# A change to a kernel

A Trainium2 kernel in Tile for eight cores. Each change is traced through the code before it is run; then its result is given, and at the end why.

## The inputs

From the reference program:

~~~python
D_MODEL = 1024
BATCH = 1
SEQ = 256
DEPTH = 2
GRID_W = 64
CTX_LEN = 256
N_MIXERS = 2
N_ATT_LAYERS = (DEPTH + 1) // 2
N_MLSTM_LAYERS = DEPTH // 2
ATT_HEADS = 8
ATT_KV_HEADS = 2
ATT_GROUP = ATT_HEADS // ATT_KV_HEADS
ATT_HEAD_DIM = D_MODEL // ATT_HEADS
ROPE_PAIRS_PER_AXIS = ATT_HEAD_DIM // 4
ROPE_THETA = 10000.0
Q_BLOCK = 128
MLSTM_HEADS = 4
MLSTM_V_DIM = D_MODEL // MLSTM_HEADS
MLSTM_QK_DIM = MLSTM_V_DIM // 2
MLSTM_CONV_W = 3
MLSTM_CHUNK = 64
D_FF = 2816
N_MOD = 9
DEEPNORM_ALPHA = (2.0 * DEPTH) ** 0.25
DEEPNORM_BETA = (8.0 * DEPTH) ** -0.25
LN_EPS = 1e-5
RMS_EPS = 1e-6
kernel_name = "hybrid_gqa_mlstm_macaron_dit"
_drawn_inputs = setup_float32
def setup_float32(seed: int = 0) -> dict:
    key = jax.random.key(0)
    ks = jax.random.split(key, 24)
    D = D_MODEL
    HQK = MLSTM_HEADS * MLSTM_QK_DIM
    HV = MLSTM_HEADS * MLSTM_V_DIM
    att_cols = (ATT_HEADS + 2 * ATT_KV_HEADS) * ATT_HEAD_DIM
    ml_cols = 2 * HQK + HV + D + 4 * MLSTM_HEADS
    def nrm(k, shape, scale):
        return jax.random.normal(k, shape, jnp.float32) * scale
    forget_b = jnp.linspace(3.0, 6.0, MLSTM_HEADS, dtype=jnp.float32)
    gnoise = nrm(ks[15], (N_MLSTM_LAYERS, 4, MLSTM_HEADS), 0.1)
    gate_b = gnoise + jnp.stack([jnp.zeros_like(forget_b), forget_b, jnp.zeros_like(forget_b), forget_b], axis=0)[None]
    return {
        "x": nrm(ks[0], (BATCH, SEQ, D), 1.0),
        "c": nrm(ks[1], (BATCH, D), 1.0),
        "ctx": nrm(ks[2], (BATCH, CTX_LEN, D), 1.0),
        "c_ctx": nrm(ks[3], (D,), 1.0),
        "ada_w": nrm(ks[4], (DEPTH, D, N_MOD * D), 0.5 * D ** -0.5),
        "ada_b": nrm(ks[5], (DEPTH, N_MOD * D), 0.02),
        "ln_g": 1.0 + nrm(ks[6], (DEPTH, 3, D), 0.02),
        "ln_b": nrm(ks[7], (DEPTH, 3, D), 0.02),
        "ffn_w_in": nrm(ks[8], (DEPTH, 2, D, 2 * D_FF), D ** -0.5),
        "ffn_w_out": nrm(ks[9], (DEPTH, 2, D_FF, D), DEEPNORM_BETA * D_FF ** -0.5),
        "att_w_in": nrm(ks[10], (N_ATT_LAYERS, D, att_cols), D ** -0.5),
        "att_q_gain": 1.0 + nrm(ks[11], (N_ATT_LAYERS, ATT_HEAD_DIM), 0.02),
        "att_k_gain": 1.0 + nrm(ks[12], (N_ATT_LAYERS, ATT_HEAD_DIM), 0.02),
        "att_w_out": nrm(ks[13], (N_ATT_LAYERS, D, D), DEEPNORM_BETA * D ** -0.5),
        "ml_w_in": nrm(ks[14], (N_MLSTM_LAYERS, D, ml_cols), D ** -0.5),
        "ml_gate_b": gate_b.reshape(N_MLSTM_LAYERS, 4 * MLSTM_HEADS),
        "ml_conv_w": nrm(ks[16], (N_MLSTM_LAYERS, MLSTM_CONV_W, 2 * HQK), MLSTM_CONV_W ** -0.5),
        "ml_conv_b": nrm(ks[17], (N_MLSTM_LAYERS, 2 * HQK), 0.02),
        "ml_norm_g": 1.0 + nrm(ks[18], (N_MLSTM_LAYERS, D), 0.02),
        "ml_w_out": nrm(ks[19], (N_MLSTM_LAYERS, D, D), DEEPNORM_BETA * D ** -0.5),
    }
def setup_float32(seed=0):
    import zlib
    import numpy as np
    out = dict(_drawn_inputs(seed))
    spreads = {}
    factors = {'ctx': 3.983,
     'ada_b': 6.562,
     'att_q_gain': 23.268,
     'att_k_gain': 28.307,
     'ml_conv_b': 8.0,
     'ml_norm_g': 47.761}
    for name, (base, spread) in spreads.items():
        noise = np.random.default_rng([zlib.crc32(name.encode()), seed]).standard_normal(out[name].shape)
        drawn = base * np.exp(spread * noise) if base else spread * noise
        out[name] = __import__('jax').numpy.asarray(drawn.astype(out[name].dtype))
    for name, factor in factors.items():
        out[name] = (out[name] * factor).astype(out[name].dtype)
    return out
def setup_inputs():
    return {k: jnp.asarray(v).astype(jnp.bfloat16) for k, v in setup_float32(0).items()}
~~~

## The kernel

This version passes the check below. Parts that the changes do not touch are left out, as marked.

~~~python
import numpy as np
from concourse import bass, mybir
BF = mybir.dt.bfloat16
F32 = mybir.dt.float32
I32 = mybir.dt.int32
A = mybir.AluOpType
AF = mybir.ActivationFunctionType
AX = mybir.AxisListType.X
RG = [list(range(8))]
D = 1024
DFF = 2816
FS = 352
ALPHA = 4.0 ** 0.25
LN_EPS = 1e-5
RMS_EPS = 1e-6
BIG = 1e30
RSQRT_MAGIC = float(0x5F3759DF)
def input_shard_spec():
    return {}
def _tables():
    p = np.arange(128)
    s, t = p[:, None], p[None, :]
# ... lines 23 to 41 left out
class _Clock:
    def __init__(self):
        self.t = 0.0
        self.flags = {}
    def flag(self, name, delay):
        self.flags[name] = self.t + delay
    def run(self, gens):
        state = []
        for g in gens:
            state.append([g, None, 0.0, 0.0, 1, 0.0])
        live = [s for s in state if self._step(s, self.t)]
        while live:
            ready = []
            for s in live:
                if s[1] is not None:
                    if s[1] not in self.flags:
                        continue
                    s[2] = max(s[2], self.flags[s[1]])
                    s[3] = s[2]
                    s[1] = None
                    self._resume(s)
                    if s[1] is not None:
                        continue
                ready.append(s)
            ready = [s for s in ready if s[0] is not None]
            live = [s for s in live if s[0] is not None]
            if not ready:
                if not live:
                    break
                continue
            now = [s for s in ready if s[2] <= self.t]
            if now:
                s = min(now, key=lambda s: (s[4], s[3]))
            else:
                s = min(ready, key=lambda s: (s[2], s[4]))
            self.t = max(self.t, s[2]) + s[5]
            if not self._step(s, self.t):
                live.remove(s)
    def _resume(self, s):
        self._step(s, s[2])
    def _step(self, s, t):
# ... lines 83 to 87 left out
        if isinstance(y, str):
            s[1] = y
            s[2] = t
            return True
        urgency, cost, delay = y
        s[2] = t + delay
        if delay > 0 or s[4] != urgency:
            s[3] = s[2]
        s[4], s[5] = urgency, cost
        return True
def kernel(tc, ins, outs):
    nc = tc.nc
    V, S, T, G = nc.vector, nc.scalar, nc.tensor, nc.gpsimd
    consts_np, head_np = _tables()
    consts_d = nc.inline_tensor(consts_np, name="consts_tab")
    head_d = nc.inline_tensor(head_np, name="head_tab")
    pid = nc.sync.partition_id()
    pair = pid // 2
    quad = pid // 4
    other = pair * 4 + 1 - pid
    clk = _Clock()
    w = tc.sbuf_pool(name="w", bufs=1)
    act = tc.sbuf_pool(name="act", bufs=1)
    mid = tc.sbuf_pool(name="mid", bufs=2)
    ps = tc.psum_pool(name="ps", bufs=1)
    with w as w, act as act, mid as mid, ps as ps:
        def bank(tag, bufs, dt=F32, n=512):
            return ps.tile([128, n], dt, tag=tag, bufs=bufs, name=tag)
        loads = []
        def ld(out, in_, gap=3):
            i = nc.sync.dma_start(out=out, in_=in_)
            loads.append(i)
            if gap and len(loads) > gap:
                tc.add_manual_dep(i.ins, loads[-1 - gap].ins.name,
                                  mybir.DependencyInfo(mybir.DependencyClass.Sync, mybir.DependencyReason.DATA),
                                  reason="bounded outstanding loads")
            return i
        rowsA = w.tile([19, 128], BF, name="rowsA")
        ld(rowsA[0:8], ins["c"][0].rearrange("(k q) -> k q", q=128), 0)
        ld(rowsA[8:16], ins["c_ctx"][:].rearrange("(k q) -> k q", q=128), 0)
        adaw0 = w.tile([128, 8, 384], BF, name="adaw0")
        adaw1 = w.tile([128, 8, 768], BF, tag="ada", name="adaw1")
        adaw2 = w.tile([128, 8, 1152], BF, tag="ada", name="adaw2")
        ld(adaw0[:], ins["ada_w"][0][:, bass.ds(pid * 384, 384)].rearrange("(k p) c -> p k c", p=128), 0)
        ld(rowsA[16:19], ins["ada_b"][0][bass.ds(pid * 384, 384)].rearrange("(j q) -> j q", q=128), 0)
        xin = w.tile([128, 4, D], BF, tag="early", name="xin")
        ld(xin[:, 0:2], ins["ctx"][0].rearrange("(b p) d -> p b d", p=128), 0)
        win = [[None] * 2 for _ in range(2)]
        wout = [[None] * 2 for _ in range(2)]
        def load_win(layer, n):
            wi = w.tile([128, 8, 2, FS], BF, tag="win", bufs=3, name=f"win{layer}{n}")
            win[layer][n] = wi
            for h in range(2):
                ld(wi[:, :, h, :],
                   ins["ffn_w_in"][layer, n][:, bass.ds(pid * FS + h * DFF, FS)].rearrange("(k p) c -> p k c", p=128))
        def load_wout(layer, n):
            wo = w.tile([128, 3, D], BF, tag="wout", bufs=3, name=f"wout{layer}{n}")
            wout[layer][n] = wo
            src = ins["ffn_w_out"][layer, n]
            ld(wo[:, 0:2], src[bass.ds(pid * FS, 256), :].rearrange("(c p) d -> p c d", p=128))
            ld(wo[0:96, 2], src[bass.ds(pid * FS + 256, 96), :])
        load_win(0, 0)
        ld(xin[:, 2:4], ins["x"][0].rearrange("(b p) d -> p b d", p=128))
        load_wout(0, 0)
        xown = w.tile([32, 2, D], BF, name="xown")
        ld(xown[:, 0], ins["ctx"][0][bass.ds(pid * 32, 32), :])
        ld(xown[:, 1], ins["x"][0][bass.ds(pid * 32, 32), :])
        rowsB = w.tile([96, 128], BF, name="rowsB")
        ld(rowsB[0:48], ins["ln_g"][:].rearrange("l n (k q) -> (l n k) q", q=128))
        ld(rowsB[48:96], ins["ln_b"][:].rearrange("l n (k q) -> (l n k) q", q=128))
        rowsC = w.tile([24, 128], BF, name="rowsC")
        ld(rowsC[0:6], ins["ada_b"][0][bass.ds(pid * 768 + 3072, 768)].rearrange("(j q) -> j q", q=128))
        ld(rowsC[6:15], ins["ada_b"][1][bass.ds(pid * 1152, 1152)].rearrange("(j q) -> j q", q=128))
        for h in range(2):
            ld(adaw1[:, 4 * h:4 * h + 4],
               ins["ada_w"][0][512 * h:512 * h + 512, bass.ds(pid * 768 + 3072, 768)].rearrange("(k p) c -> p k c", p=128))
        watt = w.tile([128, 8, 384], BF, name="watt")
        aw = ins["att_w_in"][0]
        for i, off in enumerate([pid * 128, quad * 128 + 1024, quad * 128 + 1280]):
            ld(watt[:, :, i * 128:(i + 1) * 128], aw[:, bass.ds(off, 128)].rearrange("(k p) c -> p k c", p=128))
        gains = w.tile([128, 2, 128], BF, name="gains")
        ld(gains[:, 0], ins["att_q_gain"][0].partition_broadcast(128))
        ld(gains[:, 1], ins["att_k_gain"][0].partition_broadcast(128))
        cst = w.tile([128, 10, 128], F32, name="cst")
        ld(cst[:], consts_d[:].rearrange("p (a b) -> p a b", a=10))
        watto = w.tile([128, D], BF, name="watto")
        ld(watto[:], ins["att_w_out"][0][bass.ds(pid * 128, 128), :])
        load_win(0, 1)
        load_wout(0, 1)
        for h in range(4):
            ld(adaw2[:, 2 * h:2 * h + 2],
               ins["ada_w"][1][256 * h:256 * h + 256, bass.ds(pid * 1152, 1152)].rearrange("(k p) c -> p k c", p=128))
        for j in range(3):
            ld(rowsC[15 + 2 * j:17 + 2 * j],
               ins["ml_conv_w"][0][j].rearrange("(h q) -> h q", h=2)[:, bass.ds(pair * 128, 128)])
        ld(rowsC[21:23], ins["ml_conv_b"][0].rearrange("(h q) -> h q", h=2)[:, bass.ds(pair * 128, 128)])
        ld(rowsC[23:24], ins["ml_norm_g"][0:1, bass.ds(pid * 128, 128)])
        load_win(1, 0)
        load_wout(1, 0)
        mw = ins["ml_w_in"][0]
        wv = w.tile([128, 8, 272], BF, name="wv")
        ld(wv[:, :, 0:128], mw[:, bass.ds(pid * 128 + 1024, 128)].rearrange("(k p) c -> p k c", p=128))
        ld(wv[:, :, 128:256], mw[:, bass.ds(other * 128 + 1024, 128)].rearrange("(k p) c -> p k c", p=128))
        ld(wv[:, :, 256:272], mw[:, 3072:3088].rearrange("(k p) c -> p k c", p=128))
        wqko = w.tile([128, 8, 3, 128], BF, name="wqko")
        for i, off in enumerate([pair * 128, pair * 128 + 512, pid * 128 + 2048]):
            ld(wqko[:, :, i], mw[:, bass.ds(off, 128)].rearrange("(k p) c -> p k c", p=128))
        gateb = w.tile([128, 16], BF, name="gateb")
        ld(gateb[:], ins["ml_gate_b"][0].partition_broadcast(128))
        headm = w.tile([128, 16], F32, name="headm")
        ld(headm[:], head_d[bass.ds(pid, 1), :].rearrange("a b -> (a b)").partition_broadcast(128))
        wmlo = w.tile([128, D], BF, name="wmlo")
        ld(wmlo[:], ins["ml_w_out"][0][bass.ds(pid * 128, 128), :])
        load_win(1, 1)
        load_wout(1, 1)
        ident = w.tile([128, 128], BF, name="ident")
        G.memset(ident[:], 1.0)
        G.affine_select(out=ident[:], in_=ident[:], compare_op=A.is_equal, fill=0.0, base=0,
                        pattern=[[-1, 128]], channel_multiplier=1)
        onesm = w.tile([128, 128], BF, name="onesm")
        V.memset(onesm[:], 1.0 / D)
        zeros = w.tile([128, 512], F32, name="zeros")
        V.memset(zeros[:], 0.0)
        onesf = w.tile([128, 128], F32, name="onesf")
        V.memset(onesf[:], 1.0)
        def rsqrt(v, shape, tag, iters, fill=()):
            fill = list(fill)
            y = mid.tile(shape, F32, tag=tag + "y", name=tag + "y")
            t = mid.tile(shape, F32, tag=tag + "t", name=tag + "t")
            V.tensor_scalar(y[:].bitcast(I32), v.bitcast(I32), -0.5, RSQRT_MAGIC - float(1 << 22), A.mult, A.add)
            for _ in range(iters):
                V.tensor_tensor(t[:], y[:], y[:], A.mult)
                if fill:
                    fill.pop(0)()
                V.tensor_tensor(t[:], t[:], v, A.mult)
                if fill:
                    fill.pop(0)()
                V.scalar_tensor_tensor(y[:], t[:], 1.5, y[:], A.subtract, A.mult)
            for f in fill:
                f()
            return y
        def exchange(dst, src, stream, **pat):
            with tc.collective(replica_groups=RG, shared_outs=[dst], sems=1, stream=stream) as cc:
                (recv,) = cc.sems
                inc = cc.remote_dma_broadcast_einops(dst, src, remote_sem=recv, **pat)
                cc.wait_inc(recv, inc, acquire=[dst])
        cs = w.tile([128, 8, 2], BF, name="cs")
        vecA = w.tile([128, 19], F32, name="vecA")
        vecC = w.tile([128, 24], F32, name="vecC")
        def cond():
            pt = bank("tp", 1, BF, 1024)
            T.transpose(pt[:, 0:19], rowsA[:], ident[0:19, 0:19])
            V.tensor_copy(vecA[:], pt[:, 0:19])
            sil = w.tile([128, 16], F32, name="sil")
            S.activation(sil[:], vecA[:, 0:16], AF.Tanh, scale=0.5)
            V.scalar_tensor_tensor(sil[:], sil[:], 1.0, vecA[:, 0:16], A.add, A.mult)
            V.tensor_scalar(cs[:, :, 1], sil[:, 0:8], 0.5, None, A.mult)
            V.tensor_scalar(cs[:, :, 0], sil[:, 8:16], 0.5, None, A.mult)
        parts = []
        def ada_part(n, wt, vec, lo, name):
            pm = bank("sm", 2)
            pmv = pm[:, 0:2 * n].rearrange("p (m s) -> p m s", s=2)
            for j in range(n):
                if j % 3 == 0:
                    yield 2, 0.8, 0
                for k in range(8):
                    T.matmul(pmv[:, j], lhsT=wt[:, k, j * 128:(j + 1) * 128], rhs=cs[:, k], start=(k == 0), stop=(k == 7))
            snd = w.tile([128, n, 2], F32, name="mods" + name)
            V.tensor_tensor(snd[:], pmv, vec.unsqueeze(2).to_broadcast([128, n, 2]), A.add)
            rcv = w.tile([128, n, 8, 2], F32, name="modr" + name)
            exchange(rcv[:].rearrange("p m d s -> p (m d s)").rearrange("p (r f) -> p r f", r=8),
                     snd[:].rearrange("p m s -> p (m s)"), "m", repeat="R p f -> S p R f")
            parts.append((lo, lo + n, rcv))
        def mod(layer, m, s):
            j = layer * 9 + m
            for lo, hi, t in parts:
                if lo <= j < hi:
                    return t[:, j - lo, :, s]
            raise KeyError(j)
        def gate_vec(layer, m, coef, s):
            g = w.tile([128, 8], F32, name=f"gate{layer}{m}{s}")
            V.tensor_scalar(g[:], mod(layer, m, s), coef, None, A.mult)
            return g
        hs = [w.tile([128, 2, 8, 32], BF, name=f"hs{s}") for s in range(2)]
        sc0 = w.tile([128, 8, 2], F32, name="sc0")
        xm = [None, None]
        def residual(s, ha):
            G.tensor_copy(hs[s][:, 0], ha)
            G.tensor_tensor(hs[s][:, 1], ha, hs[s][:, 0], A.subtract)
        def turn(s):
            pts = []
            for half in range(2):
                pt = bank("tp", 1, BF, 1024) if (s, half) == (1, 1) else bank("mm", 3, BF, 1024)
                for d4 in range(4):
                    d = half * 4 + d4
                    for b in range(2):
                        T.transpose(pt[:, d4 * 256 + b * 128:d4 * 256 + b * 128 + 128],
                                    xin[:, 2 * s + b, d * 128:(d + 1) * 128], ident[:])
                pts.append(pt)
            return pts
        def initial(s, pts):
            modA = parts[0][2]
            x = act.tile([128, 8, 8, 32], BF, tag=f"xm{s}", name=f"xm{s}")
            for half in range(2):
                for d4 in range(4):
                    d = half * 4 + d4
                    o = x[:, :, d, :]
                    i = pts[half][:, d4 * 256:(d4 + 1) * 256].rearrange("p (r t) -> p r t", r=8)
                    if d % 2 == 0:
                        S.activation(o, i, AF.Identity, scale=sc0[:, d, s:s + 1], bias=modA[:, 0, d, s:s + 1])
                    else:
                        V.tensor_scalar(o, i, sc0[:, d, s:s + 1], modA[:, 0, d, s:s + 1], A.mult, A.add)
            xm[s] = x
        def own(s):
            pt = bank("tp", 1, BF, 1024)
            for d in range(8):
                T.transpose(pt[:, d * 32:(d + 1) * 32], xown[:, s, d * 128:(d + 1) * 128], ident[0:32, 0:32])
            ha = mid.tile([128, 8, 32], F32, tag="ha", name="ha")
            V.tensor_scalar(ha[:], pt[:, 0:256].rearrange("p (d t) -> p d t", d=8), ALPHA, None, A.mult)
            residual(s, ha[:])
        lnv = w.tile([128, 96], F32, name="lnv")
        lna = w.tile([128, 96], F32, name="lna")
        def vectors():
            pt = bank("tp", 1, BF, 1024)
            T.transpose(pt[:, 0:96], rowsB[:], ident[0:96, 0:96])
            V.tensor_copy(lnv[:], pt[:, 0:96])
            V.tensor_scalar(lna[:], lnv[:], ALPHA, None, A.mult)
        def vectors_c(lo, hi):
            pt = bank("tp", 1, BF, 1024)
            T.transpose(pt[:, 0:hi], rowsC[0:hi], ident[0:hi, 0:hi])
            V.tensor_copy(vecC[:, lo:hi], pt[:, lo:hi])
        def ln_g(l, n, t):
            return t[:, (l * 3 + n) * 8:(l * 3 + n) * 8 + 8]
        def ln_b(l, n, t):
            return t[:, 48 + (l * 3 + n) * 8:48 + (l * 3 + n) * 8 + 8]
        def prep_next(s, l, n, l2, m2):
            g1 = w.tile([128, 8], F32, name=f"g1_{l}{n}{s}")
            b1 = w.tile([128, 8], F32, name=f"b1_{l}{n}{s}")
            V.scalar_tensor_tensor(g1[:], mod(l2, m2 + 1, s), 1.0, ln_g(l, n, lnv), A.add, A.mult)
            V.scalar_tensor_tensor(b1[:], mod(l2, m2 + 1, s), 1.0, ln_b(l, n, lnv), A.add, A.mult)
            V.tensor_tensor(b1[:], b1[:], mod(l2, m2, s), A.add)
            return g1[:], b1[:]
        def project_out(s, lhs, rhs, gate):
            snd = act.tile([128, 8, 8, 32], BF, tag=f"snd{s}", name=f"snd{s}")
            n = len(lhs)
            py = {}
            def mm(d, ks):
                if d % 2 == 0 and 0 in ks:
                    py[d // 2] = bank("y", 2)
                for k in ks:
                    T.matmul(py[d // 2][:, (d % 2) * 256:(d % 2 + 1) * 256], lhsT=lhs[k][:, d * 128:(d + 1) * 128],
                             rhs=rhs[k], start=(k == 0), stop=(k == n - 1))
            def out(dp):
                for i in range(2):
                    d = dp * 2 + i
                    src = py[dp][:, i * 256:(i + 1) * 256].rearrange("p (r t) -> p r t", r=8)
                    if i == 0:
                        S.activation(snd[:, :, d, :], src, AF.Copy, scale=gate[:, d:d + 1])
                    else:
                        V.tensor_scalar(snd[:, :, d, :], src, gate[:, d:d + 1], None, A.mult)
            every = list(range(n))
            yield 1, 0.12 * (2 * n - 2), 0
            mm(0, every[:-1])
            mm(2, every[:-1])
            yield 1, 0.12 * (2 * n + 2), 0
            mm(0, every[-1:])
            mm(1, every)
            out(0)
            mm(2, every[-1:])
            mm(3, every)
            out(1)
            for dp in range(2, 4):
                yield 1, 0.12 * 2 * n, 0
                mm(2 * dp, every)
                mm(2 * dp + 1, every)
                out(dp)
            rcv = act.tile([128, 8, 256], BF, tag=f"rcv{s}", name=f"rcv{s}")
            exchange(rcv[:], snd[:].rearrange("p s d t -> p s (d t)"), s, rearrange="R p S f -> S p R f")
            rc[s] = rcv
        rc = [None, None]
        def bt(ap):
            return ap.unsqueeze(1).to_broadcast([128, 8, 32])
        def bd(ap):
            return ap.unsqueeze(2).to_broadcast([128, 8, 32])
        def norm(s, l, n, g1, b1, last=False, keep=True):
            rcv = rc[s]
            yield 0, 1.1, 3.1
            pz = bank("sm", 2)
            for i in range(2):
                T.matmul(pz[:, 0:256], lhsT=ident[:], rhs=hs[s][:, i], start=(i == 0), stop=False)
            for r in range(8):
                T.matmul(pz[:, 0:256], lhsT=ident[:], rhs=rcv[:, r], start=False, stop=(r == 7))
            z = mid.tile([128, 2, 8, 32], BF, tag="z", name="z")
            pzv = pz[:, 0:256].rearrange("p (d t) -> p d t", d=8)
            with tc.high_priority():
                S.activation(z[:, 1], pzv, AF.Square, scale=0.5 ** 0.5)
                V.tensor_copy(z[:, 0], pzv)
            yield 0, 0.3, 0.6
            pst = pz[:, 256:320]
            for d in range(8):
                T.matmul(pst, lhsT=onesm[:], rhs=z[:, :, d, :], start=(d == 0), stop=(d == 7))
            mean, e2 = pst[:, 0:32], pst[:, 32:64]
            with tc.high_priority():
                v = mid.tile([128, 32], F32, tag="v", name="v")
                mc = mid.tile([128, 32], F32, tag="mc", name="mc")
                zc = mid.tile([128, 8, 32], F32, tag="zc", name="zc")
                zg = mid.tile([128, 8, 32], F32, tag="zg", name="zg")
                V.tensor_copy(mc[:], mean)
                V.scalar_tensor_tensor(v[:], mc[:], 0.5, mc[:], A.mult, A.mult)
                V.tensor_tensor(v[:], e2, v[:], A.subtract)
                V.tensor_scalar(v[:], v[:], 0.0, 0.5 * LN_EPS, A.max, A.add)
                y = rsqrt(v[:], [128, 32], "ln", 2, [
                    lambda: V.tensor_tensor(zc[:], pzv, bt(mc[:]), A.subtract),
                    lambda: V.tensor_tensor(zg[:], zc[:], bd(g1), A.mult)])
                V.tensor_tensor(zg[:], zg[:], bt(y[:]), A.mult)
                xo = act.tile([128, 8, 32], BF, tag=f"xo{s}", name=f"xo{s}")
                V.tensor_tensor(xo[:], zg[:], bd(b1), A.add)
                if last:
                    fin.append(xo)
                    return
                x = act.tile([128, 8, 8, 32], BF, tag=f"xm{s}", name=f"xm{s}")
                exchange(x[:].rearrange("p r d t -> p r (d t)"), xo[:].rearrange("p d t -> p (d t)"), s,
                         repeat="R p f -> S p R f")
            if keep:
                ha = mid.tile([128, 8, 32], F32, tag="ha", name="ha")
                G.tensor_tensor(ha[:], zc[:], bt(y[:]), A.mult)
                G.tensor_tensor(ha[:], ha[:], bd(ln_g(l, n, lna)), A.mult)
                G.tensor_tensor(ha[:], ha[:], bd(ln_b(l, n, lna)), A.add)
                residual(s, ha[:])
            xm[s] = x
        fin = []
        def ffn(s, l, n, gate, delay):
            wi, wo = win[l][n], wout[l][n]
            a = []
            for f in range(3):
                fw = 128 if f < 2 else 96
                pu = []
                for part in range(2):
                    yield 1, 0.96, delay
                    delay = 0
                    p = bank("mm", 3)
                    for k in range(8):
                        T.matmul(p[0:fw, 0:256], lhsT=wi[:, k, part, f * 128:f * 128 + fw],
                                 rhs=xm[s][:, :, k, :], start=(k == 0), stop=(k == 7))
                    pu.append(p)
                    if part == 0:
                        th = mid.tile([128, 256], F32, tag="th", name="th")
                        S.activation(th[0:fw], p[0:fw, 0:256], AF.Tanh, scale=0.5)
                        V.scalar_tensor_tensor(th[0:fw], th[0:fw], 1.0, p[0:fw, 0:256], A.add, A.mult)
                g = act.tile([128, 256], BF, tag=f"a{f}{s}", name=f"a{f}{s}")
                V.tensor_tensor(g[0:fw], th[0:fw], pu[1][0:fw, 0:256], A.mult)
                a.append(g[0:fw])
            yield from project_out(s, [wo[:, 0], wo[:, 1], wo[0:96, 2]], a, gate)
        kT = w.tile([128, 4, 128], BF, name="kT")
        vA = w.tile([128, 4, 128], BF, name="vA")
        qT = w.tile([128, 4, 128], BF, name="qT")
        ropes = w.tile([128, 2, 2, 256], F32, name="ropes")
        gainf = w.tile([128, 2, 128], F32, name="gainf")
        def att_tables():
            G.tensor_copy(gainf[:], gains[:])
            sw = gainf[:].rearrange("p i (a h j) -> p i a h j", a=2, h=2)
            for b in range(2):
                for i in range(2):
                    G.tensor_tensor(ropes[:, b, 0, i * 128:(i + 1) * 128], cst[:, 6 + b], gainf[:, i], A.mult)
                    sv = cst[:, 8 + b].rearrange("p (a h j) -> p a h j", a=2, h=2)
                    ov = ropes[:, b, 1, i * 128:(i + 1) * 128].rearrange("p (a h j) -> p a h j", a=2, h=2)
                    for hh in range(2):
                        G.tensor_tensor(ov[:, :, hh], sv[:, :, hh], sw[:, i, :, 1 - hh], A.mult)
        def by_token(s):
            x = act.tile([128, 2, 8, 128], BF, tag="xt", name="xt")
            for b in range(2):
                i = xm[s][:, 4 * b:4 * b + 4].rearrange("p r d t -> p d r t")
                o = x[:, b].rearrange("p d (r t) -> p d r t", r=4)
                V.tensor_copy(o[:, 0:4], i[:, 0:4])
                S.copy(o[:, 4:8], i[:, 4:8])
            return x
        def att_qkv(s, delay):
            xt = by_token(s)
            ss = mid.tile([128, 4], F32, tag="ass", name="ass")
            rot = mid.tile([128, 2, 256], F32, tag="rot", name="rot")
            r2 = mid.tile([128, 256], F32, tag="r2", name="r2")
            for b in range(2):
                blk = 2 * s + b
                yield 1, 1.4, delay + 0.8
                delay = -0.8
                pq = bank("mm", 3)
                for k in range(8):
                    T.matmul(pq[:, 0:384], lhsT=xt[:, b, k], rhs=watt[:, k], start=(k == 0), stop=(k == 7))
                sq = mid.tile([128, 128], F32, tag="asq", name="asq")
                for i in range(2):
                    S.activation(sq[:], pq[:, i * 128:(i + 1) * 128], AF.Square, accum_out=ss[:, 2 * b + i:2 * b + i + 1])
                S.copy(vA[:, blk], pq[:, 256:384])
                if s == 0:
                    V.tensor_tensor(rot[:, b], pq[:, 0:256], gainf[:].rearrange("p i f -> p (i f)"), A.mult)
                else:
                    V.tensor_tensor(rot[:, b], pq[:, 0:256], ropes[:, b, 0], A.mult)
                    sv = pq[:, 0:256].rearrange("p (a h j) -> p a h j", h=2, j=32)
# ... lines 485 to 490 left out
            qk = mid.tile([128, 4, 128], BF, tag="qk", name="qk")
            for j in range(4):
                src = rot[:, j // 2, (j % 2) * 128:(j % 2 + 1) * 128]
                if j % 2 == 0:
                    V.tensor_scalar(qk[:, j], src, r[:, j:j + 1], None, A.mult)
                else:
                    S.activation(qk[:, j], src, AF.Copy, scale=r[:, j:j + 1])
            yield 0, 0.4, 4.2
            pt = bank("tp", 1, BF, 1024)
            for i in range(2):
                for b in range(2):
                    T.transpose(pt[:, (2 * i + b) * 128:(2 * i + b + 1) * 128], qk[:, 2 * b + i], ident[:])
            V.tensor_copy(qT[:, 2 * s:2 * s + 2], pt[:, 0:256].rearrange("p (b t) -> p b t", b=2))
            S.copy(kT[:, 2 * s:2 * s + 2], pt[:, 256:512].rearrange("p (b t) -> p b t", b=2))
        def att_mix(s):
            nk = 2 if s == 0 else 4
            scale = 128.0 ** -0.5
            pT = mid.tile([128, 4, 256], BF, tag="pT", name="pT")
            pes = []
            yield 0, 0.5, 0.5
            for b in range(2):
# ... lines 512 to 514 left out
                mx = mid.tile([128, 3], F32, tag="mx", name="mx")
                V.tensor_reduce(mx[:, 0:1], pscore[:, 0:nk * 128], AX, A.max)
                V.tensor_scalar(mx[:, 0:1], mx[:, 0:1], -scale, None, A.mult)
                pe = mid.tile([128, 512], BF, tag="pe", name="pe")
# ... lines 519 to 534 left out
            o = act.tile([128, 256], BF, tag="attn_o", name="attn_o")
# ... lines 536 to 538 left out
        qM = w.tile([128, 256], BF, name="qM")
        kM = w.tile([128, 4, 128], BF, name="kM")
        vM = w.tile([128, 4, 258], BF, name="vM")
        V.memset(vM[:, :, 256:258], 1.0)
        late = w.tile([128, 2048], F32, tag="early", name="late")
        og = late[:, 1792:2048]
        gts = w.tile([128, 4, 4], F32, name="gts")
        gbh = w.tile([128, 16], F32, name="gbh")
        def conv_silu(src, j, out):
            c = mid.tile([128, 256], F32, tag="cv", name="cv")
            V.tensor_scalar(c[:], src, vecC[:, 17 + j:18 + j], vecC[:, 21 + j:22 + j], A.mult, A.add)
            V.scalar_tensor_tensor(c[:, 1:256], src[:, 0:255], vecC[:, 15 + j:16 + j], c[:, 1:256], A.mult, A.add)
            V.scalar_tensor_tensor(c[:, 0:255], src[:, 1:256], vecC[:, 19 + j:20 + j], c[:, 0:255], A.mult, A.add)
            th = mid.tile([128, 256], F32, tag="th", name="th")
            S.activation(th[:], c[:], AF.Tanh, scale=0.5)
            V.scalar_tensor_tensor(out, th[:], 1.0, c[:], A.add, A.mult)
        def ml_proj(s, delay):
            x = xm[s]
            xt = by_token(s)
            for b in range(2):
                yield 1, 1.1, delay + 0.8
                delay = -0.8
                pv = bank("mm", 3)
                for k in range(8):
                    T.matmul(pv[:, 0:272], lhsT=xt[:, b, k], rhs=wv[:, k], start=(k == 0), stop=(k == 7))
                gg = mid.tile([128, 16], F32, tag="gg", name="gg")
                V.tensor_tensor(gg[:], pv[:, 256:272], gateb[:], A.add)
                V.tensor_tensor(gg[:], gg[:], headm[:], A.mult)
                V.tensor_reduce(gts[:, :, 2 * s + b:2 * s + b + 1], gg[:].rearrange("p (g h) -> p g h", g=4), AX, A.add)
                S.copy(vM[:, 2 * s + b, 0:256], pv[:, 0:256])
            yield 1, 0.96, 0
            pk = bank("mm", 3)
            for k in range(8):
                T.matmul(pk[:, 0:256], lhsT=wqko[:, k, 1], rhs=x[:, :, k, :], start=(k == 0), stop=(k == 7))
            conv_silu(pk[:, 0:256], 1, kM[:, 2 * s:2 * s + 2].rearrange("p b t -> p (b t)"))
            if s == 1:
                yield 1, 0.96, 0
                pq = bank("mm", 3)
                for k in range(8):
                    T.matmul(pq[:, 0:256], lhsT=wqko[:, k, 0], rhs=x[:, :, k, :], start=(k == 0), stop=(k == 7))
                conv_silu(pq[:, 0:256], 0, qM[:])
                yield 1, 0.96, 0
                po = bank("mm", 3)
                for k in range(8):
                    T.matmul(po[:, 0:256], lhsT=wqko[:, k, 2], rhs=x[:, :, k, :], start=(k == 0), stop=(k == 7))
                S.activation(og, po[:, 0:256], AF.Tanh, scale=0.5)
        ORD = ([0, 1, 2, 3], [1, 0, 3, 2])
        def ml_mix():
            lf = w.tile([128, 2, 4], F32, name="lf")
            ig = w.tile([128, 2, 4], F32, name="ig")
            z = w.tile([128, 2, 4], F32, name="lfz")
# ... lines 590 to 595 left out
            S.activation(z[:], z[:], AF.Ln, bias=onesf[:, 0:1])
            V.scalar_tensor_tensor(lf[:], lf[:], 0.0, z[:], A.min, A.subtract)
            pre = w.tile([128, 2, 4], F32, name="pre")
            V.memset(pre[:, :, 0:1], 0.0)
            for j in range(1, 4):
                V.tensor_tensor(pre[:, :, j:j + 1], pre[:, :, j - 1:j], lf[:, :, j - 1:j], A.add)
            pF = bank("sm", 2)
            for di in range(2):
                T.matmul(pF[:, di * 4:di * 4 + 4], lhsT=cst[:, 2 + di], rhs=lf[:, di], start=True, stop=False)
                T.matmul(pF[:, di * 4:di * 4 + 4], lhsT=onesf[:], rhs=pre[:, di], start=False, stop=True)
            Fc = w.tile([128, 2, 4], F32, name="Fc")
            V.tensor_copy(Fc[:], pF[:, 0:8].rearrange("p (a b) -> p a b", a=2))
            gs = w.tile([128, 2, 4], F32, name="gs")
            V.tensor_tensor(gs[:], ig[:], Fc[:], A.subtract)
            M = []
            for di in range(2):
                pg = bank("mm", 3)
                for j in range(4):
                    dg = mid.tile([128, 128], F32, tag="dg", name="dg")
# ... lines 615 to 618 left out
                if di == 1:
                    mr = late[:, 1024:1280]
                    V.tensor_copy(mr, m[:, 511:255:-1])
                    M.append(mr)
                else:
                    M.append(m[:, 256:512])
            pM = bank("sm", 2)
            for di in range(2):
                for tb in range(2):
                    T.matmul(pM[:, di * 2 + tb:di * 2 + tb + 1], lhsT=M[di][0:1, tb * 128:(tb + 1) * 128],
                             rhs=onesf[0:1, 0:1], start=True, stop=True)
            fl = w.tile([128, 2, 2], F32, name="fl")
            for di in range(2):
                for tb in range(2):
                    j = ORD[di].index(2 + tb)
                    V.tensor_tensor(fl[:, di, tb:tb + 1], Fc[:, di, j:j + 1], pM[:, di * 2 + tb:di * 2 + tb + 1], A.add)
            S.activation(fl[:], fl[:], AF.Exp, scale=-1.0)
            dm = late[:, 1280:1792].rearrange("p (a b t) -> p a b t", a=2, b=2)
            for di in range(2):
                for tb in range(2):
                    V.tensor_tensor(dm[:, di, tb], M[di][:, tb * 128:(tb + 1) * 128], cst[:, 4 + di], A.add)
            P = [[None] * 4 for _ in range(2)]
            sscale = 0.25 * 128.0 ** -0.5
            for b in range(4):
                pS = bank("mm", 3)
                T.matmul(pS[:, 0:256], lhsT=kM[:, b], rhs=qM[:], start=True, stop=True)
                for di in range(2):
                    j = ORD[di].index(b)
                    wt = mid.tile([128, 256], F32, tag="wt", name="wt")
                    pp = w.tile([128, 256], BF, name=f"P{di}{b}")
                    bias = gs[:, di, j:j + 1]
                    if b < 2:
                        lo, hi = 0, 256
                        S.activation(wt[:], M[di], AF.Exp, scale=-1.0, bias=bias)
                    else:
                        tb = b - 2
                        S.activation(wt[:, tb * 128:(tb + 1) * 128], dm[:, di, tb], AF.Exp, scale=-1.0, bias=bias)
                        lo, hi = tb * 128, tb * 128 + 128
                        if (di == 0 and tb == 0) or (di == 1 and tb == 1):
                            ob = 1 - tb
                            S.activation(wt[:, ob * 128:(ob + 1) * 128], M[di][:, ob * 128:(ob + 1) * 128], AF.Exp,
                                         scale=-1.0, bias=bias)
                            lo, hi = 0, 256
                    V.scalar_tensor_tensor(pp[:, lo:hi], pS[:, lo:hi], sscale, wt[:, lo:hi], A.mult, A.mult)
                    P[di][b] = pp
            hh = w.tile([128, 2, 256], F32, name="hh")
            for tb in range(2):
                den = mid.tile([128, 2], F32, tag="den", name="den")
                ph = []
                for di in range(2):
                    p = bank("mm", 3)
                    blocks = [0, 1, 2 + tb] + ([2] if (di == 0 and tb == 1) else []) + (
                        [3] if (di == 1 and tb == 0) else [])
                    for i, b in enumerate(blocks):
                        T.matmul(p[:, 0:257], lhsT=P[di][b][:, tb * 128:(tb + 1) * 128], rhs=vM[:, b, 0:257],
                                 start=(i == 0), stop=(i == len(blocks) - 1))
                    S.activation(den[:, di:di + 1], p[:, 256:257], AF.Abs)
                    ph.append(p)
# ... lines 677 to 680 left out
            mv = w.tile([128, 2, 2], F32, name="mv")
            for tb in range(2):
                bs = mid.tile([128, 6], F32, tag="bs", name="bs")
                V.bn_stats(bs[:], hh[:, tb])
                V.bn_aggr(mv[:, tb], bs[:])
            vv = w.tile([128, 2], F32, name="vv")
            V.tensor_scalar(vv[:], mv[:, :, 1], LN_EPS, 0.5, A.add, A.mult)
            r = rsqrt(vv[:], [128, 2], "rml", 2)
            pt = bank("tp", 1, BF, 1024)
            for tb in range(2):
                hn = mid.tile([128, 128], BF, tag="hn", name="hn")
                V.tensor_scalar(hn[:], hh[:, tb, 0:128], mv[:, tb, 0:1], r[:, tb:tb + 1], A.subtract, A.mult)
                T.transpose(pt[:, tb * 128:(tb + 1) * 128], hn[:], ident[:])
            V.tensor_scalar(og, og, 1.0, vecC[:, 23:24], A.add, A.mult)
            o = act.tile([128, 256], BF, tag="ml_o", name="ml_o")
            V.tensor_tensor(o[:], pt[:, 0:256], og, A.mult)
            return o
        def ctx():
            pts = turn(0)
            yield "modA"
            initial(0, pts)
            yield from ffn(0, 0, 0, gate_vec(0, 2, 0.25, 0), 1.5)
            own(0)
            yield "modB"
            yield from norm(0, 0, 0, *prep_next(0, 0, 0, 0, 3))
            yield from att_qkv(0, 6.0)
            clk.flag("ctx_kv", 0.0)
            yield from att_mix(0)
            yield from project_out(0, [watto[:]], [att_o[0][:]], gate_vec(0, 5, 1.0, 0))
            yield from norm(0, 0, 1, *prep_next(0, 0, 1, 0, 6))
            yield from ffn(0, 0, 1, gate_vec(0, 8, 0.25, 0), 6.0)
            yield "modC"
            yield from norm(0, 0, 2, *prep_next(0, 0, 2, 1, 0))
            yield from ffn(0, 1, 0, gate_vec(1, 2, 0.25, 0), 6.0)
            yield from norm(0, 1, 0, *prep_next(0, 1, 0, 1, 3), keep=False)
            yield from ml_proj(0, 6.0)
            clk.flag("ctx_ml", 0.0)
        def lat():
            pts = turn(1)
            yield "modA"
            initial(1, pts)
            yield from ffn(1, 0, 0, gate_vec(0, 2, 0.25, 1), 3.0)
            own(1)
            yield "modB"
            yield from norm(1, 0, 0, *prep_next(1, 0, 0, 0, 3))
            yield from att_qkv(1, 6.0)
            yield "ctx_kv"
            yield from att_mix(1)
            yield from project_out(1, [watto[:]], [att_o[1][:]], gate_vec(0, 5, 1.0, 1))
            yield from norm(1, 0, 1, *prep_next(1, 0, 1, 0, 6))
            yield from ffn(1, 0, 1, gate_vec(0, 8, 0.25, 1), 6.0)
            yield "modC"
            yield from norm(1, 0, 2, *prep_next(1, 0, 2, 1, 0))
            yield from ffn(1, 1, 0, gate_vec(1, 2, 0.25, 1), 6.0)
            yield from norm(1, 1, 0, *prep_next(1, 1, 0, 1, 3))
            yield from ml_proj(1, 6.0)
            yield "ctx_ml"
            yield 1, 8.0, 0
            o = ml_mix()
            yield from project_out(1, [wmlo[:]], [o[:]], gate_vec(1, 5, 0.5, 1))
            yield from norm(1, 1, 1, *prep_next(1, 1, 1, 1, 6))
            yield from ffn(1, 1, 1, gate_vec(1, 8, 0.25, 1), 6.0)
            yield from norm(1, 1, 2, ln_g(1, 2, lnv), ln_b(1, 2, lnv), last=True)
        def ada():
            cond()
            yield from ada_part(3, adaw0, vecA[:, 16:19], 0, "A")
            V.tensor_scalar(sc0[:], parts[0][2][:, 1], 1.0, None, A.add)
            clk.flag("modA", 3.0)
            yield 2, 0.1, 6.0
            vectors()
            vectors_c(0, 15)
            yield from ada_part(6, adaw1, vecC[:, 0:6], 3, "B")
            clk.flag("modB", 0.0)
            att_tables()
            yield 2, 0.1, 16.0
            yield from ada_part(9, adaw2, vecC[:, 6:15], 9, "C")
            clk.flag("modC", 0.0)
            vectors_c(15, 24)
        with tc.manual_schedule(engines={mybir.EngineType.PE}):
            clk.run([ada(), ctx(), lat()])
            pt = bank("tp", 1, BF, 1024)
            for d in range(8):
                T.transpose(pt[0:32, d * 128:(d + 1) * 128], fin[0][:, d, :], ident[:])
        fo = w.tile([32, D], BF, name="fo")
        V.tensor_copy(fo[:], pt[0:32, :])
        fall = w.tile([32, 8, D], BF, tag="ada", name="fall")
        exchange(fall[:], fo[:], 1, repeat="R p f -> S p R f")
        nc.sync.dma_start(out=outs[0][0].rearrange("(r t) d -> t r d", r=8), in_=fall[:])
~~~

## The check

Each version is built for the chip and then run in the instruction-level simulator with its race detector on. The run must end, and the outputs must be finite and agree with the reference within bounds. A version can fail by a data race, a semaphore race, a deadlock, NaN or inf, wrong values, a read of memory that it has not written, or a refusal by the build. The simulator fills memory that was never written with NaN and refuses most reads of bytes that still belong to an earlier tile. Tile gives a tile its slot at its first write; tiles of one tag take their slots in the order in which the code first writes them, while other ready work may be reordered; a deadlock over slots is found when the kernel is built. The race detector takes semaphore waits and drains, with what follows from them, as order. Queue order serves between TensorE's matmuls and transposes, except in the row-tile case below; on another engine it does not order a compute instruction's write after an earlier compute instruction's read, whatever the distance. It also counts as data races, when nothing orders them, two engines on one PSUM bank and 32-partition quadrant, reads included; two matmuls from different row tiles of one tiling mode into one bank and quadrant; and two Pool instructions in which different Q7 cores both read or both write the same 16 partitions, the cores being counted from each operand's start partition. A wait on an engine's compute instruction covers its earlier compute instructions. Most reads of SBUF or PSUM bytes last written under another tensor's name are refused, padding included.

## Change 1, to the kernel above

~~~diff
--- before.py
+++ after.py
@@ -114,24 +114,27 @@
         def bank(tag, bufs, dt=F32, n=512):
             return ps.tile([128, n], dt, tag=tag, bufs=bufs, name=tag)
         loads = []
+        started = 0
         def ld(out, in_, gap=3):
             i = nc.sync.dma_start(out=out, in_=in_)
             loads.append(i)
-            if gap and len(loads) > gap:
+            if gap and len(loads) > gap + started + 3:
                 tc.add_manual_dep(i.ins, loads[-1 - gap].ins.name,
                                   mybir.DependencyInfo(mybir.DependencyClass.Sync, mybir.DependencyReason.DATA),
                                   reason="bounded outstanding loads")
             return i
-        rowsA = w.tile([19, 128], BF, name="rowsA")
-        ld(rowsA[0:8], ins["c"][0].rearrange("(k q) -> k q", q=128), 0)
-        ld(rowsA[8:16], ins["c_ctx"][:].rearrange("(k q) -> k q", q=128), 0)
+        rowsA = w.tile([16, 128], BF, name="rowsA")
+        nc.scalar.dma_start(out=rowsA[0:8], in_=ins["c"][0].rearrange("(k q) -> k q", q=128))
+        nc.scalar.dma_start(out=rowsA[8:16], in_=ins["c_ctx"][:].rearrange("(k q) -> k q", q=128))
         adaw0 = w.tile([128, 8, 384], BF, name="adaw0")
         adaw1 = w.tile([128, 8, 768], BF, tag="ada", name="adaw1")
         adaw2 = w.tile([128, 8, 1152], BF, tag="ada", name="adaw2")
         ld(adaw0[:], ins["ada_w"][0][:, bass.ds(pid * 384, 384)].rearrange("(k p) c -> p k c", p=128), 0)
-        ld(rowsA[16:19], ins["ada_b"][0][bass.ds(pid * 384, 384)].rearrange("(j q) -> j q", q=128), 0)
+        rowsA2 = w.tile([3, 128], BF, name="rowsA2")
+        ld(rowsA2[:], ins["ada_b"][0][bass.ds(pid * 384, 384)].rearrange("(j q) -> j q", q=128), 0)
         xin = w.tile([128, 4, D], BF, tag="early", name="xin")
         ld(xin[:, 0:2], ins["ctx"][0].rearrange("(b p) d -> p b d", p=128), 0)
+        started = len(loads)
         win = [[None] * 2 for _ in range(2)]
         wout = [[None] * 2 for _ in range(2)]
         def load_win(layer, n):
@@ -236,20 +239,24 @@
         vecC = w.tile([128, 24], F32, name="vecC")
         def cond():
             pt = bank("tp", 1, BF, 1024)
-            T.transpose(pt[:, 0:19], rowsA[:], ident[0:19, 0:19])
-            V.tensor_copy(vecA[:], pt[:, 0:19])
+            T.transpose(pt[:, 0:16], rowsA[:], ident[0:16, 0:16])
+            V.tensor_copy(vecA[:, 0:16], pt[:, 0:16])
             sil = w.tile([128, 16], F32, name="sil")
             S.activation(sil[:], vecA[:, 0:16], AF.Tanh, scale=0.5)
             V.scalar_tensor_tensor(sil[:], sil[:], 1.0, vecA[:, 0:16], A.add, A.mult)
             V.tensor_scalar(cs[:, :, 1], sil[:, 0:8], 0.5, None, A.mult)
             V.tensor_scalar(cs[:, :, 0], sil[:, 8:16], 0.5, None, A.mult)
+            pt = bank("tp", 1, BF, 1024)
+            T.transpose(pt[:, 0:3], rowsA2[:], ident[0:3, 0:3])
+            V.tensor_copy(vecA[:, 16:19], pt[:, 0:3])
         parts = []
-        def ada_part(n, wt, vec, lo, name):
+        def ada_part(n, wt, vec, lo, name, delay):
             pm = bank("sm", 2)
             pmv = pm[:, 0:2 * n].rearrange("p (m s) -> p m s", s=2)
             for j in range(n):
                 if j % 3 == 0:
-                    yield 2, 0.8, 0
+                    yield 0, 0.8, delay
+                    delay = 0
                 for k in range(8):
                     T.matmul(pmv[:, j], lhsT=wt[:, k, j * 128:(j + 1) * 128], rhs=cs[:, k], start=(k == 0), stop=(k == 7))
             snd = w.tile([128, n, 2], F32, name="mods" + name)
@@ -277,7 +284,7 @@
         def turn(s):
             pts = []
             for half in range(2):
-                pt = bank("tp", 1, BF, 1024) if (s, half) == (1, 1) else bank("mm", 3, BF, 1024)
+                pt = bank("y", 2, BF, 1024)
                 for d4 in range(4):
                     d = half * 4 + d4
                     for b in range(2):
@@ -333,7 +340,7 @@
             py = {}
             def mm(d, ks):
                 if d % 2 == 0 and 0 in ks:
-                    py[d // 2] = bank("y", 2)
+                    py[d // 2] = bank("mm", 3) if d == 4 else bank("y", 2)
                 for k in ks:
                     T.matmul(py[d // 2][:, (d % 2) * 256:(d % 2 + 1) * 256], lhsT=lhs[k][:, d * 128:(d + 1) * 128],
                              rhs=rhs[k], start=(k == 0), stop=(k == n - 1))
@@ -346,19 +353,12 @@
                     else:
                         V.tensor_scalar(snd[:, :, d, :], src, gate[:, d:d + 1], None, A.mult)
             every = list(range(n))
-            yield 1, 0.12 * (2 * n - 2), 0
-            mm(0, every[:-1])
-            mm(2, every[:-1])
-            yield 1, 0.12 * (2 * n + 2), 0
-            mm(0, every[-1:])
-            mm(1, every)
-            out(0)
-            mm(2, every[-1:])
-            mm(3, every)
-            out(1)
-            for dp in range(2, 4):
-                yield 1, 0.12 * 2 * n, 0
-                mm(2 * dp, every)
+            yield 1, 0.12 * (3 * n - 3), 0
+            for d in (0, 2, 4):
+                mm(d, every[:-1])
+            for dp in range(4):
+                yield 1, 0.12 * (n + 1 if dp < 3 else 2 * n), 0
+                mm(2 * dp, every[-1:] if dp < 3 else every)
                 mm(2 * dp + 1, every)
                 out(dp)
             rcv = act.tile([128, 8, 256], BF, tag=f"rcv{s}", name=f"rcv{s}")
@@ -389,15 +389,13 @@
             mean, e2 = pst[:, 0:32], pst[:, 32:64]
             with tc.high_priority():
                 v = mid.tile([128, 32], F32, tag="v", name="v")
-                mc = mid.tile([128, 32], F32, tag="mc", name="mc")
                 zc = mid.tile([128, 8, 32], F32, tag="zc", name="zc")
                 zg = mid.tile([128, 8, 32], F32, tag="zg", name="zg")
-                V.tensor_copy(mc[:], mean)
-                V.scalar_tensor_tensor(v[:], mc[:], 0.5, mc[:], A.mult, A.mult)
+                V.scalar_tensor_tensor(v[:], mean, 0.5, mean, A.mult, A.mult)
                 V.tensor_tensor(v[:], e2, v[:], A.subtract)
                 V.tensor_scalar(v[:], v[:], 0.0, 0.5 * LN_EPS, A.max, A.add)
                 y = rsqrt(v[:], [128, 32], "ln", 2, [
-                    lambda: V.tensor_tensor(zc[:], pzv, bt(mc[:]), A.subtract),
+                    lambda: V.tensor_tensor(zc[:], pzv, bt(mean), A.subtract),
                     lambda: V.tensor_tensor(zg[:], zc[:], bd(g1), A.mult)])
                 V.tensor_tensor(zg[:], zg[:], bt(y[:]), A.mult)
                 xo = act.tile([128, 8, 32], BF, tag=f"xo{s}", name=f"xo{s}")
@@ -696,9 +694,11 @@
             V.tensor_tensor(o[:], pt[:, 0:256], og, A.mult)
             return o
         def ctx():
+            yield 0, 1.7, 1.0
             pts = turn(0)
             yield "modA"
             initial(0, pts)
+            clk.flag("lat_in", 4.5)
             yield from ffn(0, 0, 0, gate_vec(0, 2, 0.25, 0), 1.5)
             own(0)
             yield "modB"
@@ -716,8 +716,9 @@
             yield from ml_proj(0, 6.0)
             clk.flag("ctx_ml", 0.0)
         def lat():
+            yield "lat_in"
+            yield 0, 1.7, 0
             pts = turn(1)
-            yield "modA"
             initial(1, pts)
             yield from ffn(1, 0, 0, gate_vec(0, 2, 0.25, 1), 3.0)
             own(1)
@@ -743,20 +744,19 @@
             yield from norm(1, 1, 2, ln_g(1, 2, lnv), ln_b(1, 2, lnv), last=True)
         def ada():
             cond()
-            yield from ada_part(3, adaw0, vecA[:, 16:19], 0, "A")
+            yield from ada_part(3, adaw0, vecA[:, 16:19], 0, "A", 0)
             V.tensor_scalar(sc0[:], parts[0][2][:, 1], 1.0, None, A.add)
             clk.flag("modA", 3.0)
-            yield 2, 0.1, 6.0
+            yield 0, 0.3, 13.0
             vectors()
             vectors_c(0, 15)
-            yield from ada_part(6, adaw1, vecC[:, 0:6], 3, "B")
+            yield from ada_part(6, adaw1, vecC[:, 0:6], 3, "B", 0)
             clk.flag("modB", 0.0)
             att_tables()
-            yield 2, 0.1, 16.0
-            yield from ada_part(9, adaw2, vecC[:, 6:15], 9, "C")
+            yield from ada_part(9, adaw2, vecC[:, 6:15], 9, "C", 34.0)
             clk.flag("modC", 0.0)
             vectors_c(15, 24)
-        with tc.manual_schedule(engines={mybir.EngineType.PE}):
+        with tc.manual_schedule(engines={mybir.EngineType.PE, mybir.EngineType.Pool}):
             clk.run([ada(), ctx(), lat()])
             pt = bank("tp", 1, BF, 1024)
             for d in range(8):
~~~

### Trace

1. The hunks in order.
- `ld`: `started` is added, so the load-to-load dependency begins only after ten loads. `rowsA` shrinks to [16,128] and is loaded from the scalar queue. `rowsA2` [3,128] is new.
- `cond`: two transposes, both in tag "tp".
- `ada_part`: urgency 2 becomes 0, with a `delay` argument.
- `turn`: both halves take tag "y" instead of "mm" and "tp".
- `project_out`: three banks are opened early, `d == 4` from "mm".
- `norm`: `mc` is gone and `mean` is read straight from PSUM.
- `ctx`, `lat`, `ada`: new flag `lat_in`, new yields and delays.
- `manual_schedule`: Pool joins PE.

2. Loads: does the closure work? `started = 0` is bound before `ld` is called and becomes 3 after `adaw0`, `rowsA2` and `xin`. The test is then `len(loads) > 9`. Load 4 and load 9 get no dependency; load 10 depends on `loads[-4]`, load 7. The index exists, so this only widens the outstanding window. Each tile's consumer still has its own dependency on the load. Nothing is left unordered.

3. `rowsA` and `rowsA2`: who writes the bytes read? The two scalar-queue DMAs write rows 0:8 and 8:16, and `T.transpose(pt[:, 0:16], rowsA[:], ident[0:16, 0:16])` reads exactly 16. `rowsA2[:]` is written whole before the [3,128] transpose. `vecA` columns 0:16 and 16:19 are each written by a copy before `sil` and `ada_part` A read them. The second "tp" tile follows the copy out of the first, so one slot suffices. A 3-column bf16 transpose pads the following half-word, which no one reads. Closed by `V.tensor_copy(vecA[:, 16:19], pt[:, 0:3])`.

4. "y" in `turn`: can its two banks be wanted while `project_out` holds them? Run the clock. Chunk A of `ada` ends at 0.8 and flags modA at 3.8. `ctx` starts at 1.0 and performs `turn(0)` at 2.7, taking both "y" slots. It then resumes on modA with `self.t` at 2.7, traces `initial(0)`, which reads both, and flags `lat_in` at 7.2. Its ffn is ready at 5.3. Two parts bring t to 6.26 and 7.22. `lat` is then ready at urgency 0, so `turn(1)` and `initial(1)` are traced at about 8.92. `ctx` still has ffn parts to go, so no "y" tile of `project_out` is open. The order is turn(0), readers, turn(1), readers, project. No cycle.

5. `project_out`: `mm(0)`, `mm(2)`, `mm(4)` take y, y and mm. The loop then runs dp 0: last k of d=0, all of d=1, `out(0)`; dp 1: d=2, d=3; dp 2: d=4, d=5; dp 3 opens d=6, the third "y" tile, after `out(0)` has been traced. For n=1, `every[:-1]` is empty, so the early calls do nothing: `0 in ks` is false. The banks then open in the loop through `every[-1:]`, which is [0]. `py` is set in both cases.
For n=3 `start` clears has_written over the bank. The d=1 group starts only after d=0's last matmul, so an open group is not cut.

6. Could the other stream interleave inside `project_out` and want a slot? Zero-delay yields at the same urgency keep `s[3]`, so urgency 1 is first come, first served. Urgency 0 steps in `norm` and `ada_part` use "sm", and `att_qkv`'s transpose uses "tp". `att_mix` is partly left out; its banks cannot be judged here.

7. "sm" has two slots, and `ada_part` now competes at urgency 0. Part B precedes flag modB, and no `norm` starts before modB. Part C's later chunks use delay 0 and keep the older `s[3]`, so C runs contiguously. It blocks only if both norms sit between their two halves, 0.6 apart, at that moment. That is narrow, and the printed lines do not show it happening.

8. Pool in the manual schedule: Pool order is trace order, as PE's is. `residual` and `att_tables` read data produced by earlier traced instructions, so the two fixed orders are both consistent with one sequence. No cycle appears from data.

9. `norm`: are the new operands legal? `pz = bank("sm", 2)` is PSUM, `pst = pz[:, 256:320]`, and `mean` is `pst[:, 0:32]`. The new line `V.scalar_tensor_tensor(v[:], mean, 0.5, mean, A.mult, A.mult)` therefore has two tensor inputs in PSUM. The old line read `mc[:]` twice from SBUF after `V.tensor_copy(mc[:], mean)`.
The fill `V.tensor_tensor(zc[:], pzv, bt(mean), A.subtract)` likewise takes `pzv` and `mean`, both in PSUM. A [128,8,32] broadcast is a tensor input, not a [P,1] pointer scalar, so the scalar exemption does not apply.

10. The Trainium skill's PSUM page says that a VectorE instruction may take at most one tensor input from PSUM; given two, the second is read as zeros with no error. The other printed VectorE lines keep to one: `V.tensor_tensor(v[:], e2, v[:], ...)`, `V.tensor_tensor(g[0:fw], th[0:fw], pu[1]...)`. The two new lines break the rule in every `norm`, on every schedule.

11. What follows? If the rule is checked at build, the first such instruction is refused. If it is not, mean squared becomes 0 and `zc` is left uncentred. The values stay finite and are wrong by the mean, which may be small against the deviation across 1024 features. The Trainium skill does not say which of the tools checks it.

12. Weighing. Loads, "y" reuse and Pool order close on printed lines. The "sm" contention is only possible, while the two-PSUM operands are certain. An operand rule of the hardware is broken in plain sight, so refusal at build is the forecast. Wrong values come next, and a pass remains if the tools do not model the rule.

Verdict before the run: the build refuses it (chance of passing: 30 in 100).

### Result

The version was refused by the build.

~~~text
AssertionError: scalar_tensor_tensor: in0 and in1 cannot both be in PSUM; an instruction reads at most one non-scalar input from PSUM (copy one to SBUF first)
~~~

## Trying a fix

Steps 9 and 10 found it: the message's in0 and in1 are both `mean` in `V.scalar_tensor_tensor(v[:], mean, 0.5, mean, ...)`. The `zc` subtraction of `bt(mean)` from `pzv` repeats the slip. A repair can supply the mean from SBUF to both, through one copy, `mc`.

~~~diff
--- before.py
+++ after.py
@@ -392,9 +392,11 @@
                 zc = mid.tile([128, 8, 32], F32, tag="zc", name="zc")
                 zg = mid.tile([128, 8, 32], F32, tag="zg", name="zg")
-                V.scalar_tensor_tensor(v[:], mean, 0.5, mean, A.mult, A.mult)
+                mc = mid.tile([128, 32], F32, tag="mc", name="mc")
+                V.tensor_copy(mc[:], mean)
+                V.scalar_tensor_tensor(v[:], mc[:], 0.5, mc[:], A.mult, A.mult)
                 V.tensor_tensor(v[:], e2, v[:], A.subtract)
                 V.tensor_scalar(v[:], v[:], 0.0, 0.5 * LN_EPS, A.max, A.add)
                 y = rsqrt(v[:], [128, 32], "ln", 2, [
-                    lambda: V.tensor_tensor(zc[:], pzv, bt(mean), A.subtract),
+                    lambda: V.tensor_tensor(zc[:], pzv, bt(mc[:]), A.subtract),
                     lambda: V.tensor_tensor(zg[:], zc[:], bd(g1), A.mult)])
                 V.tensor_tensor(zg[:], zg[:], bt(y[:]), A.mult)
~~~

The square now reads SBUF twice, and the subtraction reads one PSUM operand and one SBUF operand, as in the passing kernel. The `mc` tile costs 128 bytes per partition in each of two slots, which fitted before. The refusal may have hidden a slot deadlock: part C and two open norms would want three "sm" banks of two, and `att_mix` is partly left out. Both seem less likely than a pass. Chance of passing: 80 in 100.

The patched version passed the check.

The run confirms that reading the mean from SBUF in both places satisfies the build, and that neither feared deadlock occurs; the patched version was not run on a chip. The patch cures the fault. It gives up one part of the change, dropping the `mc` copy. The multiply could instead take `mean` as one input and `mc` as the other. The forecast on `att_mix` rested on left-out lines.

## Why change 1 failed

A VectorE instruction may take at most one tensor input from PSUM; the build's message and the Trainium skill's PSUM page both state it. Before the change `mc` in SBUF protected both the square and the subtraction. The subtraction is traced later, inside `rsqrt`, so the failing build never reached it, and no run tested that line alone.

On a chip. The build refuses this version, so no program exists and nothing reaches a chip.

The trace in hindsight. The forecast was right. Step 9 decided it by finding both operands in `pz`, and step 10 supplied the rule.

False: step 1, "begins only after ten loads". `ld` appends before its test, so the tenth load is the first to get the dependency, as step 2 counts it. Step 4's clock holds: the change removes `yield "modA"` from `lat`, and `yield 1, 0.96, delay` is the next stop after `initial(1)`, so `turn(1)` and `initial(1)` are traced in one step near 8.92.

Step 6 stopped at left-out lines of `att_mix`, and step 7 left the "sm" contention as possible; the refused build did not reach scheduling. The patched version keeps every yield and bank of the change and passes, so neither point leads to a deadlock in it. Step 11's doubt, whether a tool checks the rule, is settled: the build does.

To carry over. When a change drops an SBUF copy of a PSUM value, check each VectorE instruction that now reads PSUM directly for a second tensor input from PSUM; a broadcast tensor view counted as one here by the skill page's rule, though the build stopped before that line.
